# A change to a kernel

A Trainium2 kernel in Tile. Each change is traced through the code before it is run; then its result is given, and at the end why.

## The inputs

From the reference program:

~~~python
D_MODEL = 1024
BATCH = 1
SEQ = 2048
DEPTH = 1
MEM_LEN = 256
HEAD_DIM = 64
CHUNK = 128
A_GROUPS = 4
A_WIDTH = D_MODEL // 2
A_GROUP_W = A_WIDTH // A_GROUPS
SWA_HEADS = 4
SWA_KV_HEADS = 2
SWA_WIDTH = SWA_HEADS * HEAD_DIM
SWA_KV_WIDTH = SWA_KV_HEADS * HEAD_DIM
WINDOW = 128
MEM_HEADS = 4
MEM_WIDTH = MEM_HEADS * HEAD_DIM
MIX_WIDTH = A_WIDTH + SWA_WIDTH + MEM_WIDTH
IN_WIDTH = 2 * A_WIDTH + SWA_WIDTH + 2 * SWA_KV_WIDTH + MEM_WIDTH + MIX_WIDTH
N_BUCKETS = 32
MAX_DISTANCE = 128
EPS = 1e-6
NEG = -1e30
kernel_name = "hymba_gmlp_swa_sink_memxattn_layer"
_drawn_inputs = setup_inputs
def setup_inputs(seed: int = 0) -> dict:
    key = jax.random.key(seed)
    ks = jax.random.split(key, 16)
    f32 = jnp.float32
    x = jax.random.normal(ks[0], (BATCH, SEQ, D_MODEL), f32)
    mem = jax.random.normal(ks[1], (BATCH, MEM_LEN, D_MODEL), f32)
    pre_norm_g = 1.0 + 0.05 * jax.random.normal(ks[2], (DEPTH, D_MODEL), f32)
    post_norm_g = 1.0 + 0.05 * jax.random.normal(ks[3], (DEPTH, D_MODEL), f32)
    mem_norm_g = 1.0 + 0.05 * jax.random.normal(ks[4], (DEPTH, D_MODEL), f32)
    w_in = jax.random.normal(ks[5], (DEPTH, D_MODEL, IN_WIDTH), f32) * D_MODEL ** -0.5
    w_mem_kv = jax.random.normal(ks[6], (DEPTH, D_MODEL, 2 * MEM_WIDTH), f32) * D_MODEL ** -0.5
    v_norm_g = 1.0 + 0.05 * jax.random.normal(ks[7], (DEPTH, A_WIDTH), f32)
    v_norm_b = 0.02 * jax.random.normal(ks[8], (DEPTH, A_WIDTH), f32)
    w_spatial = jax.random.normal(ks[9], (DEPTH, A_GROUPS, CHUNK, CHUNK), f32) * CHUNK ** -0.5
    b_spatial = 1.0 + 0.1 * jax.random.normal(ks[10], (DEPTH, A_GROUPS, CHUNK), f32)
    attn_sinks = 0.5 * jax.random.normal(ks[11], (DEPTH, SWA_HEADS), f32)
    rel_bias = 0.5 * jax.random.normal(ks[12], (N_BUCKETS, SWA_HEADS), f32)
    w_out = jax.random.normal(ks[13], (DEPTH, MIX_WIDTH, D_MODEL), f32) * MIX_WIDTH ** -0.5
    return {"x": x, "mem": mem, "pre_norm_g": pre_norm_g, "post_norm_g": post_norm_g,
            "mem_norm_g": mem_norm_g, "w_in": w_in, "w_mem_kv": w_mem_kv,
            "v_norm_g": v_norm_g, "v_norm_b": v_norm_b, "w_spatial": w_spatial,
            "b_spatial": b_spatial, "attn_sinks": attn_sinks, "rel_bias": rel_bias,
            "w_out": w_out}
def setup_inputs(seed=0):
    import zlib
    import numpy as np
    out = dict(_drawn_inputs(seed))
    spreads = {}
    factors = {'mem_norm_g': 8.0,
     'v_norm_g': 16.544,
     'v_norm_b': 42.891,
     'attn_sinks': 64.0,
     'b_spatial': 5.411,
     'rel_bias': 8.0}
    for name, (base, spread) in spreads.items():
        noise = np.random.default_rng([zlib.crc32(name.encode()), seed]).standard_normal(out[name].shape)
        drawn = base * np.exp(spread * noise) if base else spread * noise
        out[name] = __import__('jax').numpy.asarray(drawn.astype(out[name].dtype))
    for name, factor in factors.items():
        out[name] = (out[name] * factor).astype(out[name].dtype)
    return out
~~~

## The kernel

This version passes the check below. Parts that the changes do not touch are left out, as marked.

~~~python
import math
from contextlib import ExitStack
import concourse.bass as bass
import concourse.tile as tile
from concourse import mybir
from concourse.masks import make_identity
from concourse._compat import with_exitstack
F32 = mybir.dt.float32
F32R = mybir.dt.float32r
AF = mybir.ActivationFunctionType
ALU = mybir.AluOpType
AX = mybir.AxisListType
P = 128
D = 1024
KC = D // P
SEQ = 2048
TS = 512
# ... lines 18 to 25 left out
W_OPS = ("B11", "B21", "B22", "T1", "T2", "T3", "T4")
# ... lines 27 to 56 left out
LAST_SEQ = (("T1", 0), ("B21", 0), ("T1", 1), ("B22", 0), ("B21", 1), ("T1", 2),
            ("B22", 1), ("B21", 2), ("T1", 3), ("B22", 2), ("B21", 3), ("B22", 3))
FIRST_OPS = ("B11", "T2", "T3", "T4")
# ... lines 60 to 68 left out
W_ORDER = ("B11", "T1", "B22", "T3", "T2")
LATE_OPS = ("B21", "T4")
# ... lines 71 to 112 left out
):
    nc = tc.nc
    PSUM = bass.MemoryType.PSUM
    hp = ctx.enter_context(tc.tile_pool(name="hp", bufs=1))
# ... lines 117 to 121 left out
    ps_mm = ctx.enter_context(tc.tile_pool(name="ps_mm", bufs=4, space=PSUM))
# ... lines 123 to 128 left out
    def split(hi, lo, src, lo_engine=None, urgent=False):
        a = nc.scalar.copy(hi, src)
        b = (lo_engine or nc.vector).tensor_tensor(lo, src, f32(hi), ALU.subtract)
# ... lines 132 to 147 left out
    order += [("T2", 0), ("T2", 1)]
    ready = {}
    hs = [hp.tile([P, 2, 4, TS], F32R, name=f"hs{i}") for i in range(4)]
# ... lines 151 to 157 left out
    def at_slot(i, s, k):
        return hs[i][:, s, k] if i < 4 else spare[k // 2][:, s, k % 2 * TS : k % 2 * TS + TS]
    def h(t, s, k):
        return at_slot(H_AT[t][k // 4], s, k % 4)
    def quarter(i, n):
        return hs[i][:, :, 2 * n : 2 * n + 2, :].rearrange("p s k n -> p s (k n)")
# ... lines 164 to 170 left out
    hsum_d = [{n: dram.tile([4, P, TS], F32, name=f"hd_{n}_{p}") for n in ("S1", "S3", "S4")} for p in range(2)]
# ... lines 172 to 180 left out
    def piece_of(op, g, n=1):
        src, c = {"B11": (wst[U_U : U_U + 4], 0), "B21": (wst[U_U : U_U + 4], 1), "B22": (wst[U_Z : U_Z + 4], 1),
                  "T1": (tu_d, 0), "T4": (tu_d, 1), "T3": (tz_d, 0), "T2": (tz_d, 1)}[op]
# ... lines 184 to 245 left out
    def rms_rstd(ss, n, eps, name, tag=""):
        c = ss.shape[-1]
        a = tiny.tile([P, c], F32, tag=f"rs_a{c}", name=f"rsa_{name}")
        nc.vector.tensor_scalar(a, ss, 1.0 / n, eps, ALU.mult, ALU.add)
# ... lines 250 to 252 left out
    def scale_and_shift(st, t):
        twice, apart, spread, rv = (tiny.tile([P, 16], F32, tag=f"v{n}", name=f"v{n}_{t}", bufs=2) for n in ("sum", "dif", "var", "rstd"))
        nc.vector.tensor_tensor(apart, st[:, :, 1], st[:, :, 4], ALU.subtract)
        nc.vector.scalar_tensor_tensor(spread, st[:, :, 2], P * EPS, st[:, :, 5], ALU.add, ALU.add)
        nc.vector.scalar_tensor_tensor(apart, apart, 0.25, apart, ALU.mult, ALU.mult)
        nc.vector.scalar_tensor_tensor(spread, spread, 1.0 / P, apart, ALU.mult, ALU.add)
        nc.gpsimd.tensor_tensor(rv, spread, mhalf, ALU.pow)
        nc.vector.tensor_tensor(twice, st[:, :, 1], st[:, :, 4], ALU.add)
# ... lines 261 to 291 left out
    def next_stats(t):
# ... lines 293 to 303 left out
        def rstd():
            ss = tiny.tile([P, 4], F32, tag="ss", name=f"ss_{t}")
            nc.vector.tensor_tensor(ss, parts[:, 0], parts[:, 1], ALU.add)
# ... lines 307 to 327 left out
    def first_h(xk, k):
        g = g_pre[:, k : k + 1]
        hi = h(0, 0, k)
        if k == 0:
            nc.scalar.mul(hi[:, 0:256], xk[:, 0:256], g)
            nc.vector.tensor_scalar(hi[:, 256:TS], xk[:, 256:TS], g, None, ALU.mult)
        else:
            nc.scalar.mul(hi, xk, g)
        nc.vector.scalar_tensor_tensor(h(0, 1, k), xk, g, f32(hi), ALU.mult, ALU.subtract)
    raw_x = {}
    def load_x(t, ks, tag):
# ... lines 339 to 346 left out
        step = ks[1] - ks[0]
        nc.sync.dma_start(a, xT[t, ks[0] : ks[-1] + 1 : step].rearrange("k p n -> p k n"))
# ... lines 349 to 359 left out
    def group(w, t, tag, pool=None, scaled=True, end=None):
        ps = (pool or ps_mm).tile([P, TS], F32, tag="t" if pool else "mm", name=f"g_{tag}")
        n = 0
        for k in range(KC):
            for wi, hi in ((0, 0), (0, 1), (1, 0)):
                nc.tensor.matmul(ps, w[:, wi, k * P : (k + 1) * P], h(t, hi, k),
# ... lines 366 to 371 left out
        if t == 0 and scaled:
# ... lines 373 to 396 left out
    def bias_constants():
        ad = ps_t.tile([P, 4, P], F32, tag="t", name="ad")
        nc.tensor.matmul(ad, ones, wsp, start=True, stop=True)
        for g in range(4):
            nc.vector.scalar_tensor_tensor(addend[:, g, :], ad[:, g, :], colt[:, 20 + g : 21 + g],
                                           bsp_t[:, g * P : (g + 1) * P], ALU.mult, ALU.add)
# ... lines 403 to 413 left out
    def bias_turned():
        for i in range(2):
            hs = slice(2 * i, 2 * i + 2)
            bt = ps_t.tile([P, 2, 256], F32, tag="t", name=f"bt_{i}")
            nc.tensor.matmul(bt, turn, late["rows"][:, hs, :], start=True, stop=True)
            nc.scalar.copy(bias_0[:, hs, :], bt[:, :, P:])
            nc.vector.tensor_tensor(bias[:, hs, :], bt[:, :, :P], bias_0[:, hs, :], ALU.max)
    MK = cp.tile([P, 4, 2, MEM], F32R, name="MK")
    MV = cp.tile([P, 2, 4, 2, 64], F32R, name="MV")
    def prep_memory():
# ... lines 424 to 434 left out
        mT = lambda s, k: hs[3][:, s, k // 2, k % 2 * MEM : k % 2 * MEM + MEM]
# ... lines 436 to 448 left out
    def project_memory(u):
# ... lines 450 to 452 left out
        for k in range(KC):
            for wi, hi in ((0, 0), (0, 1), (1, 0)):
                nc.tensor.matmul(ps, w[:, wi, k * P : (k + 1) * P], late["mT"](hi, k),
# ... lines 456 to 473 left out
    def turn_values(u):
# ... lines 475 to 477 left out
        hs = slice(2 * (u - 2), 2 * (u - 2) + 2)
        for i in range(2):
            r, hi = late["rstd_mem"][:, i : i + 1], MV[:, i, hs, 0, :]
            nc.scalar.mul(hi, tp[:, i], r)
            nc.vector.scalar_tensor_tensor(MV[:, i, hs, 1, :], tp[:, i], r, f32(hi), ALU.mult, ALU.subtract)
# ... lines 483 to 502 left out
    def window_unit(t, c, S, O, done):
        tag = f"b{t}_{c}"
        first = t == 0 and c == 0
# ... lines 506 to 510 left out
        for kv in range(2):
            hs = slice(2 * kv, 2 * kv + 2)
# ... lines 513 to 517 left out
            if first:
                nc.vector.scalar_tensor_tensor(Lc[:, hs, :P], lg[:, :, P:], scale, bias_0[:, hs, :], ALU.mult, ALU.add)
                continue
            nc.vector.copy_predicated(lg[:, :, P:], earlier[:, None, :].broadcast_to([P, 2, P]), lg[:, :, :P])
            nc.vector.scalar_tensor_tensor(Lc[:, hs, :P], lg[:, :, P:], scale, bias[:, hs, :], ALU.mult, ALU.add)
        nc.vector.tensor_reduce(nm, Lc[:, :, : P + 1], axis=AX.X, op=ALU.max, negate=True)
# ... lines 524 to 534 left out
        if not first:
# ... lines 536 to 542 left out
        terms = [(w, s) for s in range(2) for w in ((1,) if first else (0, 1))]
# ... lines 544 to 550 left out
        for e in range(2):
            nc.vector.tensor_tensor(O[64 * e : 64 * e + 64, :, c * P : (c + 1) * P],
                                    o[0:64, :, e * P : (e + 1) * P], oh[:, :, e * P : (e + 1) * P], ALU.add)
        done()
    pTs = {}
    def memory_unit(t, h, cc, S, O, done):
# ... lines 557 to 566 left out
        nc.vector.tensor_reduce(nm, lg, axis=AX.X, op=ALU.max, negate=True)
# ... lines 568 to 593 left out
        given["vector"] = nc.vector.tensor_tensor(O()[r0 : r0 + 64, h // 2, :], o[0:64, :], oh, ALU.add)
# ... lines 595 to 598 left out
    def silu2(ps, tag, out_tag, bufs):
        G = sp.tile([P, TS], F32, tag=out_tag, name=f"Z_{tag}", bufs=bufs)
        given["scalar"] = nc.scalar.activation(G, ps, AF.Tanh, scale=0.5)
        given["vector"] = nc.vector.scalar_tensor_tensor(G, G, 1.0, ps, ALU.add, ALU.mult)
        return G
    tick, stores_due = [0], []
    def store_later(dst, src, slots=STORE_AFTER):
# ... lines 606 to 614 left out
    def weight_operands(j):
# ... lines 616 to 630 left out
        def difference(new, a, b, at):
            r[new] = r[at]
            for c in (slice(0, 512), slice(512, D)):
                nc.vector.tensor_tensor(r[new][:, c], r[a][:, c], r[b][:, c], ALU.subtract)
        work = [[lambda: operand("B11", "11"), lambda: difference("T1", "12", "11", "11")],
                [lambda: operand("T1", "T1")],
                [lambda: operand("B22", "22"), lambda: difference("T3", "22", "12", "12")],
                [lambda: operand("T3", "T3"), lambda: difference("T2", "22", "T1", "22")],
                [lambda: operand("T2", "T2")],
                [lambda: difference("T4", "21", "T2", "21"), lambda: whole("T4")]]
# ... lines 641 to 689 left out
    def mix(t, g, vg, a):
# ... lines 691 to 693 left out
        nc.vector.scalar_tensor_tensor(a.rearrange("p (a b) -> p a b", a=4), pg, g_v[:, g : g + 1],
                                       addend[:, g, None, :].broadcast_to([P, 4, P]), ALU.mult, ALU.add)
    def set_a(p):
        t0, t1 = 2 * p, 2 * p + 1
        (a, b), (c, d) = H_AT[t0], H_AT[t1]
        places = {"B11": a, "T2": SPARE, "T3": c, "T4": d, "T1": a, "B21": b, "B22": SPARE}
# ... lines 700 to 717 left out
        def product(n, banks, first, then):
# ... lines 719 to 723 left out
            for k in range(4):
                for wi, hi in ((0, 0), (0, 1), (1, 0)):
                    nc.tensor.matmul(banks[g], w[:, wi, k * P : k * P + P], at_slot(places[op], hi, k),
                                     start=first and i == 0, stop=i == 11, skip_group_check=not first)
# ... lines 728 to 730 left out
            then(g, banks[g])
            slot()
        held = {}
# ... lines 734 to 756 left out
        def added(x, bank):
            nc.vector.tensor_tensor(x, bank, x, ALU.add)
# ... lines 759 to 768 left out
        X = [ps_mm.tile([P, TS], F32, tag="mm", name=f"X{g}_{p}") for g in range(4)]
        firsts = (keep_c1, keep_u2, keep_u3, keep_u)
        for n in range(16):
            product(n, X, n < 4, firsts[n // 4])
        Y, Z = {}, {}
        lasts = {"T1": end_z1, "B21": end_u0, "B22": end_z0}
        for n in range(16, 28):
            op, g = SEQ_A[n]
            if op == "T1":
                Y[g] = ps_mm.tile([P, TS], F32, tag="mm", name=f"Y{g}_{p}")
            if op == "B21":
                Z[g] = ps_t.tile([P, TS], F32, tag="t", name=f"Z{g}_{p}")
            product(n, Z if op == "B21" else Y, op != "B22", lasts[op])
    def h_sums(p):
# ... lines 783 to 789 left out
        def whole(name, slot, k, tag, bufs):
            r[name, k] = sp.tile([P, TS], F32, tag=tag, name=f"h{name}_{p}_{k}", bufs=bufs)
            nc.vector.tensor_tensor(r[name, k], f32(at_slot(slot, 0, k)), f32(at_slot(slot, 1, k)), ALU.add)
        def scaled(name, slot, k):
# ... lines 794 to 806 left out
        for k in range(4):
# ... lines 808 to 813 left out
            if p == 0:
                yield steps.pop(0), lambda k=k: scaled("11", a, k)
                yield steps.pop(0), lambda k=k: scaled("12", b, k)
            yield steps.pop(0), lambda k=k: combine("22", "22", "21", k, ALU.add, "S1")
            yield steps.pop(0), lambda k=k: combine("21", "11", "21", k, ALU.subtract, "S3")
            yield steps.pop(0), lambda k=k: combine("11", "22", "11", k, ALU.subtract, None)
            yield steps.pop(0), lambda k=k: combine("12", "12", "11", k, ALU.subtract, "S4")
# ... lines 821 to 824 left out
        yield from ((H_SPARE[p][n], lambda n=n: new_spare(n)) for n in range(2))
        for n, (name, slot, tags) in enumerate((("S3", c, (bcs, e, bcs, e)), ("S1", a, (G, e, G, e)),
                                                ("S4", SPARE, (xk, xk, bcs, xk)))):
# ... lines 828 to 840 left out
    jobs, stages, at = {}, {}, [0]
    def load_operand(op, i):
        for j in range(2):
# ... lines 844 to 847 left out
            nc.sync.dma_start(f32(hs[i][:, :, 2 * j : 2 * j + 2, :]), there.rearrange("p s (k n) -> p s k n", k=2))
    def add_jobs(t, pairs):
        for s, job in pairs:
            assert BASE[t] + s >= at[0], (t, s)
            jobs.setdefault(BASE[t] + s, []).append(job)
    def slot():
        tick[0] += 1
        flush_stores()
        for job in jobs.pop(at[0], []):
            job()
        for stage, f in sorted(stages.pop(at[0], []), key=lambda x: x[0]):
            f()
        at[0] += 1
    def attention(t, SB, SC, O, ZB):
# ... lines 862 to 876 left out
        def stage(first, n):
            if first:
# ... lines 879 to 892 left out
    for t in range(NT):
# ... lines 894 to 898 left out
        if t == 1:
            add_jobs(t, h_sums(0))
            add_jobs(t, [(COPY_SLOT, lambda: nc.sync.dma_start(worw_d["B21"], wst[U_O + 2 : U_O + 4]))])
# ... lines 902 to 905 left out
        if t == 3:
# ... lines 907 to 909 left out
            add_jobs(t, [(Y_WEIGHTS[0], lambda: load_operand("B11", H_AT[3][1])), (Y_WEIGHTS[1], lambda: load_operand("T3", H_AT[2][1]))])
# ... lines 911 to 922 left out
        for j in range(4):
# ... lines 924 to 929 left out
            passes = [(hi, wi, kk) for hi, wi in ((0, 0), (1, 0), (0, 1)) for kk in range(2)]
# ... lines 931 to 934 left out
            for n, (i, hi, wi, kk) in enumerate(steps):
                nc.tensor.matmul(vps[i], h(t, hi, 2 * j + kk)[:, i * P : (i + 1) * P],
                                 w[:, wi, kk * 512 : (kk + 1) * 512],
                                 start=(j == 0 and (hi, wi, kk) == passes[0]),
                                 stop=(j == 3 and (hi, wi, kk) == passes[-1]))
# ... lines 940 to 976 left out
        if t == 0:
            late["mT"] = next(prep)
        ps = group(weight_unit(U_K, t), t, f"k{t}", ps_t)
        for kv in range(2):
            src = ps[64 * kv : 64 * kv + 64, :]
            split(KK[0:64, kv, 0, P:], KK[0:64, kv, 1, P:], src)
            nc.scalar.copy(KK[64:128, kv, :, P:], f32(KK[0:64, kv, :, P:]))
        if t < NT - 1:
            nc.gpsimd.tensor_copy(carry, f32(KK[:, :, :, TS:]))
        slot()
        if t == 0:
            late["mT"] = next(prep)
        def values():
            tp = ps_t.tile([P, 4, 2, 64], F32, tag="t", name=f"svt_{t}")
            for c in range(4):
                nc.tensor.transpose(tp[:, c].rearrange("p a b -> p (a b)"), svs[:, c * P : (c + 1) * P], ident)
            split(SV[:, 1:5, :, 0, :], SV[:, 1:5, :, 1, :], tp)
        add_jobs(t, [(VALUES[t], values)])
        q0 = group(weight_unit(U_Q, t), t, f"q{t}_0", scaled=False)
        SB, SC, O, ZB = [split_heads(q0, f"q{t}_0", "S0")], [], {}, {}
        slot()
        if t == 0:
            bias_constants()
            bias_turned()
        attention(t, SB, SC, O, ZB)
        def slotted(u, tag, scaled=True):
            return group(weight_unit(u, t), t, tag, scaled=scaled)
        if t == 0:
            memory_along()
            project_memory(0)
        SB.append(split_heads(slotted(U_Q + 1, f"q{t}_1", False), f"q{t}_1", "S1"))
        slot()
        for i in range(2):
            if t == 0:
                project_memory(1 + i)
            SC.append(split_heads(slotted(U_MQ + i, f"mq{t}_{i}", False), f"mq{t}_{i}", f"S{2 + i}"))
            slot()
        if t == 0:
            project_memory(3)
        def gate_bc(i):
            ps = slotted(U_Z + 4 + i, f"z{t}_{4 + i}")
            ZB[i] = silu2(ps, f"z{t}_{4 + i}", *(("a", 3) if i > 1 else ("ZB", 2)))
            slot()
        for i in range(4):
            gate_bc(i)
        if t % 2:
            set_a(t // 2)
        assert at[0] == BASE[t] + N_SLOTS[t], (t, at)
    assert not stages and not jobs and not aside, (stages, jobs)
    tick[0] += STORE_AFTER
    T2 = [weight_unit("T2", j) for j in range(2)]
    unused = [w for w in ring if all(w is not x for x in T2)][0]
    flush_stores(True)
    phase.close()
    p2 = ctx.enter_context(tc.tile_pool(name="p2", bufs=1))
    tiny2 = ctx.enter_context(tc.tile_pool(name="tiny2", bufs=2))
    gpost_bc = p2.tile([P, D], F32, name="gpost_bc")
    mhalf2 = tiny2.tile([P, 4], F32, tag="mhalf2", name="mhalf2", bufs=1)
    nc.vector.memset(mhalf2, -0.5)
    def rows(w):
        return lambda s, k: w[:, s, k, :]
    def pieces(ws):
        return lambda s, k: ws[k // 2][:, s, (k % 2) * 512 : (k % 2) * 512 + 512]
    def slot_rows(i):
        return lambda s, k: at_slot(i, s, k)
    ctx.enter_context(tc.manual_schedule(engines={getattr(mybir.EngineType, e) for e in ("PE", "SP", "DVE", "Activation", "Pool")}))
    lo, hi = slice(0, 512), slice(512, D)
    yraw, yops, held = {}, {}, {}
    PLACES = ({"11": 0, "12": 1, "21": 2, "22": 3, "S3": 4}, {"11": 1, "12": 0, "21": 2, "22": 3, "S1": 4})
    def load_y(n, p):
        yraw[n, p] = p2.tile([P, 4, TS], F32, tag=f"y{PLACES[p][n]}", name=f"y{n}_{p}")
        src = yd[2 * p + int(n[0]) - 1, 4 * (int(n[1]) - 1) : 4 * int(n[1])]
        nc.sync.dma_start(yraw[n, p], src.rearrange("k p n -> p k n"))
    def combine(new, a, op, b, p, half, into=None):
        ks = slice(2 * half, 2 * half + 2)
        if (new, p) not in yraw:
            yraw[new, p] = yraw[into, p] if into else p2.tile([P, 4, TS], F32, tag=f"y{PLACES[p][new]}", name=f"y{new}_{p}")
        nc.vector.tensor_tensor(yraw[new, p][:, ks], yraw[a, p][:, ks], yraw[b, p][:, ks], op)
    y_halves = [p2.tile([P, 2, 2, TS], F32R, name=f"yop_{i}") for i in range(3)]
    y_halves.append(unused.rearrange("p s (k n) -> p s k n", k=2))
# ... lines 1057 to 1064 stand in the diff
        nc.scalar.copy(yops[name, p][half][:, 0], yraw[name, p][:, 2 * half : 2 * half + 2])
    def rest(name, p, half):
        w = yops[name, p][half]
        nc.vector.tensor_tensor(w[:, 1], yraw[name, p][:, 2 * half : 2 * half + 2], f32(w[:, 0]), ALU.subtract)
    def squares(o, c, ss, col):
        junk = p2.tile([P, 512], F32, tag="junk", name="junk")
        nc.scalar.activation(junk, o[:, c], AF.Square, accum_out=ss[:, col : col + 1])
    def times_g(o, c):
        nc.vector.tensor_tensor(o[:, c], o[:, c], gpost_bc[:, c], ALU.mult)
    n_xr = [0]
    def residual_load(t, m):
        if n_xr[0] % 4 == 3:
            xr = p2.tile([P, D], F32, tag="xr", name=f"xr_{t}_{m}")
        else:
            xr = raw_tile(f"xr_{t}_{m}")
        n_xr[0] += 1
        nc.sync.dma_start(xr, x[t * TS + m * P : t * TS + (m + 1) * P, :])
        held["xr", t, m] = xr
    def residual_pair(t, m, place):
        xr = p2.tile([P, 2, D], F32, tag=f"y{place}", name=f"xr_{t}_{m}")
        rows2 = x[t * TS + m * P : t * TS + (m + 2) * P]
        nc.sync.dma_start(xr, rows2.rearrange("(i p) d -> p i d", i=2))
        held["xr", t, m], held["xr", t, m + 1] = xr[:, 0], xr[:, 1]
    def first_half(ss_of, p, m, col):
        s = ss_of[p][m][:, col : col + 1]
        nc.vector.tensor_scalar(s, s, 1.0 / D, EPS, ALU.mult, ALU.add)
    def row_scale(ss, col, t, m):
        a = tiny2.tile([P, 1], F32, tag="a1", name=f"a1_{t}_{m}", bufs=4)
        nc.vector.scalar_tensor_tensor(a, ss[:, col : col + 1], 1.0 / D, ss[:, 1 - col : 2 - col], ALU.mult, ALU.add)
        r = tiny2.tile([P, 1], F32, tag="r1", name=f"r1_{t}_{m}", bufs=4)
        nc.gpsimd.tensor_tensor(r, a, mhalf2[:, 0:1], ALU.pow)
        held["r", t, m] = r
    def rows_end(o, t, m, c=slice(0, D)):
        xr = held["xr", t, m]
        held["out", t, m] = into = xr if t < 2 else o
        nc.vector.scalar_tensor_tensor(into[:, c], o[:, c], held["r", t, m], xr[:, c], ALU.mult, ALU.add)
    def rows_out(t, m, c=slice(0, D), queue=None):
        (queue or nc.sync).dma_start(out[t * TS + m * P : t * TS + (m + 1) * P, c], held["out", t, m][:, c])
    work = {}
    def at(step, f, *args):
        work.setdefault(step, []).append((f, args))
    A, B = {}, {"T2": pieces(T2), "B11": slot_rows(1), "T3": slot_rows(3)}
    def place_half(i, s, j):
        return spare[j][:, s] if i == SPARE else quarter(i, j)[:, s]
    def weights(op, i):
        B[op] = slot_rows(i)
        if op not in LATE_OPS:
            load_operand(op, i)
            return
        for j in range(2):
            nc.sync.dma_start(f32(place_half(i, 1, j)), worw_d[op][j])
    def weights_rounded(i, j):
        nc.scalar.copy(place_half(i, 0, j), f32(place_half(i, 1, j)))
    def weights_rest(i, j):
        lower = place_half(i, 1, j)
        nc.vector.tensor_tensor(lower, f32(lower), f32(place_half(i, 0, j)), ALU.subtract)
    def late_weights(op, i, s, *steps):
        at(s, weights, op, i)
        for j, step in enumerate(steps):
            at(step, weights_rounded, i, j)
            at(step, weights_rest, i, j)
    def y_split(name, p, *steps):
        for n, s in enumerate(steps):
            at(s, rounded, name, p, n)
            at(s, rest, name, p, n)
    def y_sum(new, a, op, b, p, into, *steps):
        for n, s in enumerate(steps):
            at(s, combine, new, a, op, b, p, n, into)
    at(0, load_y, "12", 0)
    late_weights("B21", SPARE, 0, 3, 4)
    at(0, load_y, "11", 0)
    at(0, load_y, "21", 0)
    at(1, load_y, "22", 0)
    at(1, lambda: nc.sync.dma_start(gpost_bc, gpost.broadcast_to([P, D])))
    at(4, weights, "T1", 0)
    late_weights("T4", 2, 8, 17, 18)
    at(10, weights, "B22", 1)
    y_split("12", 0, 5, 6)
    y_sum("S3", "11", ALU.subtract, "21", 0, None, 6, 7)
    y_split("S3", 0, 9, 10)
    y_sum("S1", "21", ALU.add, "22", 0, "21", 9, 10)
    y_split("S1", 0, 12, 13)
    y_sum("S2", "22", ALU.subtract, "S3", 0, "S3", 11, 12)
    y_sum("S4", "12", ALU.subtract, "S2", 0, "12", 14, 15)
    y_split("22", 0, 16, 17)
    y_split("S4", 0, 20, 21)
    at(9, load_y, "12", 1)
    at(14, load_y, "21", 1)
    at(18, load_y, "22", 1)
# ... lines 1154 to 1162 stand in the diff
    y_split("S2", 1, 36, 37)
# ... lines 1164 to 1170 stand in the diff
        at(s + 1, lambda: rows_out(t, m))
# ... lines 1172 to 1190 stand in the diff
                f(*args)
            else:
                work.setdefault(step, []).append((f, args))
    def product(a, w, banks, first):
        for m in range(4):
            n = 0
            for k in range(4):
                for s, v in ((0, 0), (0, 1), (1, 0)):
                    nc.tensor.matmul(banks[m], a(s, k)[:, m * P : (m + 1) * P], w(v, k),
                                     start=first and n == 0, stop=n == 11, skip_group_check=not first)
                    n += 1
            yield m
# ... lines 1203 to 1215 stand in the diff
        ob = osb[p] = [p2.tile([P, D], F32, tag=f"ob{m}", name=f"ob{m}_{p}") for m in range(4)]
# ... lines 1217 to 1233 stand in the diff
                    o, cs = keep[p, name]
                    nc.scalar.copy(o[m][:, cs], c)
                do_work(step, True)
# ... lines 1237 to 1243 stand in the diff
                        nc.vector.tensor_tensor(o[:, cs], c, o[:, cs], ALU.add)
# ... lines 1245 to 1272 stand in the diff
    n_buckets, max_distance, window = 32, 128, 128
    dist = 255 - np.arange(383)
    n = np.maximum(dist, 0)
    exact = n_buckets // 2
    large = exact + (np.log(np.maximum(n, 1) / exact) / np.log(max_distance / exact)
                     * (n_buckets - exact)).astype(np.int32)
    bucket = np.where(n < exact, n, np.minimum(large, n_buckets - 1))
    valid = (dist >= 0) & (dist < window)
    hot = np.zeros((n_buckets + 1, 383), np.float32)
    hot[bucket[valid], np.nonzero(valid)[0]] = 1.0
    hot[n_buckets, ~valid] = NEG
    return hot
def kernel(**inputs):
    import numpy as np
    import concourse.bacc as bacc
    from concourse.bass_utils import run_bass_kernel_spmd
    a = {k: np.asarray(v) for k, v in inputs.items()}
    x = a["x"][0]
    mem = a["mem"][0]
    w_in, w_mem, w_out = a["w_in"][0], a["w_mem_kv"][0], a["w_out"][0]
    def by_rows(w):
        return w.reshape(KC, P, w.shape[1]).transpose(1, 0, 2)
    def channels(w, c0):
        return by_rows(w[:, c0 : c0 + P]).reshape(P, D)
    def row_pairs(w, c0, j):
        return by_rows(w[:, c0 : c0 + 512])[:, 2 * j : 2 * j + 2].reshape(P, D)
    units = [row_pairs(w_in, 512, j) for j in range(4)]
    units += [channels(w_in, c) for c in (1408, 1280, 1024, 1152, 1536, 1664)]
    units += [channels(w_in, 1792 + P * i) for i in range(8)]
    units += [channels(w_in, P * i) for i in range(4)]
    units += [row_pairs(w_out, 512 * hf, j) for hf in range(2) for j in range(4)]
    units += [channels(w_mem, P * i) for i in range(4)]
    def column(v):
        return v.reshape(-1, P).T
    arrays = {
        "x": x,
        "xT": x.reshape(NT, TS, KC, P).transpose(0, 2, 3, 1),
        "mem": mem,
        "memT": by_rows(mem.T),
        "wst": np.stack(units),
        "cols": np.concatenate([column(a["pre_norm_g"][0]), column(a["mem_norm_g"][0]),
                                column(a["v_norm_g"][0]), column(a["v_norm_b"][0])], axis=1),
        "gpost": a["post_norm_g"],
        "wspT": a["w_spatial"][0].transpose(2, 0, 1),
        "bsp": a["b_spatial"].reshape(1, 512),
        "sinks": a["attn_sinks"],
        "rel": np.concatenate([a["rel_bias"], np.ones((1, 4), a["rel_bias"].dtype)]),
        "hot": _bucket_pattern(),
    }
    arrays = {f"in_{k}": np.ascontiguousarray(arrays[k]) for k in _ORDER}
    nc = bacc.Bacc("TRN2", target_bir_lowering=False, num_devices=1, dynamic_dma_scratch_size=SCRATCH)
    args = [nc.dram_tensor(n, v.shape, mybir.dt.from_np(v.dtype), kind="ExternalInput").ap()
            for n, v in arrays.items()]
    args.append(nc.dram_tensor("out", (SEQ, D), F32, kind="ExternalOutput").ap())
    with tile.TileContext(nc, schedule_with_timeline_sim=True) as tc:
        kernel_body(tc, *args)
    r = run_bass_kernel_spmd(nc, [arrays], core_ids=[0])
    return r.results[0]["out"].reshape(1, SEQ, D)
~~~

## The check

Each version is built for the chip and then run in the instruction-level simulator with its race detector on. The run must end, and the outputs must be finite and agree with the reference within bounds. A version can fail by a data race, a semaphore race, a deadlock, NaN or inf, wrong values, a read of memory that it has not written, or a refusal by the build. The simulator fills memory that was never written with NaN and refuses most reads of bytes that still belong to an earlier tile. Tile gives a tile its slot at its first write; tiles of one tag take their slots in the order in which the code first writes them, while other ready work may be reordered; a deadlock over slots is found when the kernel is built.

## Change 1, to the kernel above

~~~diff
--- before.py
+++ after.py
@@ -1057,8 +1057,8 @@
     n_yops = [0]
     def rounded(name, p, half):
         if half == 0:
-            if p == 1 and name in ("12", "S4"):
-                yops[name, p] = [hs[2 if name == "12" else 0][:, :, 2 * n : 2 * n + 2, :] for n in range(2)]
+            if p == 1 and name == "S4":
+                yops[name, p] = [hs[0][:, :, 2 * n : 2 * n + 2, :] for n in range(2)]
             else:
                 yops[name, p] = y_halves[2 * (n_yops[0] % 2) :][:2]
                 n_yops[0] += 1
@@ -1154,9 +1154,9 @@
     at(22, load_y, "11", 1)
     at(28, weights, "B11", 1)
     at(40, weights, "B22", 1)
-    y_split("22", 1, 24, 25)
-    y_sum("S1", "21", ALU.add, "22", 1, None, 24, 25)
-    y_split("S1", 1, 28, 29)
+    y_sum("S1", "21", ALU.add, "22", 1, None, 22, 23)
+    y_split("S1", 1, 24, 25)
+    y_split("12", 1, 28, 29)
     y_sum("S3", "11", ALU.subtract, "21", 1, "21", 30, 31)
     y_split("11", 1, 32, 33)
     y_sum("S2", "S1", ALU.subtract, "11", 1, "S1", 32, 33)
@@ -1164,7 +1164,7 @@
     y_sum("S4", "12", ALU.subtract, "S2", 1, "S2", 38, 39)
     y_split("S3", 1, 40, 41)
     y_split("S4", 1, 42, 43)
-    y_split("12", 1, 34, 35)
+    y_split("22", 1, 44, 45)
     osa, osb, ssa, ssb = ([[None] * 4, [None] * 4] for _ in range(4))
     def end_of(rows_of, ss_of, p, t, m, s):
         at(s, lambda: rows_end(rows_of[p][m], t, m))
@@ -1172,19 +1172,20 @@
     for m in range(4):
         at(19 + m, first_half, ssb, 0, m, 1)
         at(19 + m, first_half, ssa, 0, m, 0)
-        at(50 + m, first_half, ssa, 1, m, 1)
+        at(41 + m, first_half, ssa, 1, m, 0)
+        at(48 + m, first_half, ssb, 1, m, 1)
     for m in range(4):
         at(19 + m, residual_load, 1, m)
         end_of(osb, ssb, 0, 1, m, 26 + m)
-        at(30 + m, residual_load, 0, m)
-        end_of(osa, ssa, 0, 0, m, (34, 35, 36, 37)[m])
-        end_of(osb, ssb, 1, 3, m, 49 + m)
+        at(29 + m, residual_load, 0, m)
+        end_of(osa, ssa, 0, 0, m, 31 + m)
+        end_of(osa, ssa, 1, 2, m, 49 + m)
         if m < 2:
-            end_of(osa, ssa, 1, 2, m, 53 + m)
-    for s, t, m, i in ((37, 3, 0, 3), (39, 3, 2, 1), (43, 2, 0, 2), (47, 2, 2, 4)):
+            end_of(osb, ssb, 1, 3, m, 53 + m)
+    for s, t, m, i in ((37, 2, 0, 1), (40, 2, 2, 0), (43, 3, 0, 2), (47, 3, 2, 4)):
         at(s, residual_pair, t, m, i)
-    at(55, lambda: rows_end(osa[1][2], 2, 2, hi))
-    at(55, rows_out, 2, 2, hi)
+    at(55, lambda: rows_end(osb[1][2], 3, 2, hi))
+    at(55, rows_out, 3, 2, hi)
     def do_work(step, now):
         for f, args in work.pop(step, []):
             if (f in (rounded, weights_rounded)) == now:
@@ -1203,13 +1204,13 @@
     def y_rows(name, p):
         if p == 0 and name in ("11", "S2"):
             return slot_rows(0 if name == "11" else 2)
-        if p == 1 and name in ("12", "S4"):
-            return slot_rows(2 if name == "12" else 0)
+        if p == 1 and name == "S4":
+            return slot_rows(0)
         w = yops[name, p]
         return lambda s, k: w[k // 2][:, s, k % 2]
     steps_of = ((("11", "B11"), ("S2", "T2"), ("12", "B21"), ("S3", "T3"), ("S1", "T1"), ("22", "T4"), ("S4", "B22")),
-                (("22", "T4"), ("S1", "T1"), ("11", "B11"), ("S2", "T2"), ("S3", "T3"), ("S4", "B22"), ("12", "B21")))
-    step, put_off = 0, []
+                (("S1", "T1"), ("12", "B21"), ("11", "B11"), ("S2", "T2"), ("S3", "T3"), ("S4", "B22"), ("22", "T4")))
+    step = 0
     for p in range(2):
         ta, tb = 2 * p, 2 * p + 1
         oa = osa[p] = [p2.tile([P, D], F32, tag=f"oa{m}", name=f"oa{m}_{p}") for m in range(4)]
@@ -1217,17 +1218,17 @@
         sa = ssa[p] = [tiny2.tile([P, 2], F32, tag=f"ssa{m}", name=f"ssa{m}_{p}") for m in range(4)]
         sb = ssb[p] = [tiny2.tile([P, 2], F32, tag=f"ssb{m}", name=f"ssb{m}_{p}") for m in range(4)]
         keep = {(0, "11"): (oa, lo), (0, "S2"): (oa, hi), (0, "S3"): (ob, hi),
-                (1, "22"): (ob, lo), (1, "S1"): (ob, hi), (1, "11"): (oa, lo), (1, "S2"): (oa, hi)}
+                (1, "S1"): (ob, hi), (1, "12"): (oa, lo), (1, "S2"): (oa, hi)}
         ends = {(0, "12"): ((oa, sa, lo),), (0, "S1"): ((ob, sb, hi),), (0, "22"): ((ob, sb, lo),), (0, "S4"): ((oa, sa, hi),),
-                (1, "S3"): ((ob, sb, hi), (ob, sb, lo)), (1, "S4"): ((oa, sa, hi),), (1, "12"): ((oa, sa, lo),)}
+                (1, "11"): ((oa, sa, lo),), (1, "S3"): ((ob, sb, hi),), (1, "S4"): ((oa, sa, hi),), (1, "22"): ((ob, sb, lo),)}
         X = Y = None
         for name, w in steps_of[p]:
-            first = name in ("11", "12", "S1") or (p, name) == (1, "22")
-            if name in ("12", "S1"):
+            first = name in ("11", "12", "S1")
+            if name == "S1" or (p, name) == (0, "12"):
                 Y = [ps_mm.tile([P, 512], F32, tag="mm", name=f"Y{m}_{p}_{name}") for m in range(4)]
             elif first:
                 X = [ps_t.tile([P, 512], F32, tag="t", name=f"X{m}_{p}_{name}") for m in range(4)]
-            banks = Y if name in ("12", "S1", "S4") else X
+            banks = Y if name in ("S1", "S4") or (p, name) == (0, "12") else X
             for m in product(y_rows(name, p), B[w], banks, first):
                 c = banks[m]
                 if (p, name) in keep:
@@ -1237,7 +1238,7 @@
                 scaled = []
                 for os, ss, cs in ends.get((p, name), ()):
                     o = os[m]
-                    if (p, name) == (0, "22"):
+                    if name == "22":
                         squares(c, slice(0, 512), ss[m], 0)
                         nc.vector.tensor_tensor(o[:, cs], c, gpost_bc[:, cs], ALU.mult)
                     else:
@@ -1245,28 +1246,17 @@
                         squares(o, cs, ss[m], int(cs is hi))
                         scaled.append((o, cs))
                 do_work(step, False)
-                def scales(p=p, name=name, m=m, ta=ta, tb=tb, sa=sa, sb=sb, scaled=scaled):
-                    if (p, name) == (1, "S3"):
-                        first_half(ssb, 1, m, 1)
-                    if (p, name) in ((0, "22"), (1, "S3")):
-                        row_scale(sb[m], 0, tb, m)
-                    elif (p, name) == (0, "S4"):
-                        row_scale(sa[m], 1, ta, m)
-                    elif (p, name) == (1, "12"):
-                        row_scale(sa[m], 0, ta, m)
-                    for o, cs in scaled:
-                        times_g(o, cs)
-                for f in put_off:
-                    f()
-                put_off = [scales]
-                if (p, name) != (1, "S3"):
-                    scales()
-                    put_off = []
+                if name == "22":
+                    row_scale(sb[m], 0, tb, m)
+                elif name == "S4":
+                    row_scale(sa[m], 1, ta, m)
+                for o, cs in scaled:
+                    times_g(o, cs)
                 step += 1
     assert not work
     for m, c, q in ((2, lo, nc.scalar), (3, hi, nc.sync), (3, lo, nc.scalar)):
-        rows_end(osa[1][m], 2, m, c)
-        rows_out(2, m, c, q)
+        rows_end(osb[1][m], 3, m, c)
+        rows_out(3, m, c, q)
 _ORDER = ["x", "xT", "mem", "memT", "wst", "cols", "gpost", "wspT", "bsp", "sinks", "rel", "hot"]
 def _bucket_pattern():
     import numpy as np
~~~

### Trace

1. The diff, hunk by hunk.
 - `rounded`: p=1 "12" moves from `hs[2]` to the rotating `y_halves`; "S4" stays on `hs[0]`.
 - `y_sum`/`y_split` of p=1: S1 summed at 22,23 and split at 24,25; "12" split at 28,29; "22" split at 44,45.
 - `first_half` for p=1: `ssa` col 0 at 41+m, `ssb` col 1 at 48+m.
 - Residual loads and row ends move; `residual_pair` tags are y1, y0, y2, y4 at 37, 40, 43, 47; t=2 ends before t=3.
 - `y_rows` follows `rounded`. `steps_of[1]` becomes S1, 12, 11, S2, S3, S4, 22.
 - `keep`, `ends`, bank choice (tags "mm" and "t"), the `row_scale` branches, removal of `put_off`, and the tail on `osb[1]`.

2. Step numbers. p=0 is unchanged: 11 0-3, S2 4-7, 12 8-11, S3 12-15, S1 16-19, 22 20-23, S4 24-27. p=1: S1 28-31, 12 32-35, 11 36-39, S2 40-43, S3 44-47, S4 48-51, 22 52-55. A step's matmuls are emitted before its `do_work`, because `product` yields after them.

3. Does the p=1 arithmetic still give four quadrants? S1 starts Y, and ob hi = S1. "12" starts an X, and oa lo = P12. "11" starts a second X (it is in `first` and not the Y case), and its end adds it: oa lo = P11+P12. S2 accumulates onto that X, and oa hi = P11+P_S2. S3 accumulates, and ob hi = X + S1. S4 accumulates on Y, and oa hi = Y + (P11+P_S2). "22" lands on X = P11+P_S2+P_S3+P22 and goes to ob lo. These match the four p=0 sums, so the algebra holds.

4. PSUM. New Y{m} at 28+m take the four "mm" slots whose last p=0 access is in S4 at 24+m. X for "12" at 32+m follows the p=0 X, finished at 23. X for "11" at 36+m follows `nc.scalar.copy(o[m][:, cs], c)` at 32+m if the "t" slots rotate by four; the `ps_t` line is left out, but every earlier X is finished by then. Flags: `start=first and n == 0` on 12, 11 and S1; the others add with `start` false. The Trainium skill's PSUM page states that a start matmul clears a whole bank's bits. Each X or Y tile is a full 2 KiB bank, so no other group is disturbed between 28 and 51.

5. Is a `y_halves` pair rewritten before its product has read it? Allocation count n: p=0 12 n0 (0,1), S3 n1 (2,3), S1 n2 (0,1), 22 n3 (2,3), S4 n4 (0,1). p=1: S1 n5 at 24 pair (2,3), last reader p=0 22 at 23. "12" n6 at 28 (0,1), last reader S4 at 27. "11" n7 at 32 (2,3), last reader S1 at 31. S2 n8 at 36 (0,1), reader 12 ended 35. S3 n9 at 40 (2,3), reader 11 ended 39. "22" n10 at 44 (0,1), reader S2 ended 43. Each rewrite comes one step after the final read, and each new operand is complete before its product. `yops["12", 1]` exists from 28, before `y_rows` asks at 32.

6. Weights. T1 in `hs[0]` (`at(4, weights, "T1", 0)`) is read at 28-31; S4 overwrites `hs[0]` at 42,43. B21 lies in SPARE and is read at 32-35. B11 loads into `hs[1]` at 28, after B22's p=0 use ended at 27, and is read at 36-39; B22 reloads at 40 and is read at 48-51. T4 lies in `hs[2]` and is now needed until 55; that is exactly why "12" left `hs[2]`, and no printed line writes it after 18. T3 in `hs[3]` and the T2 ring tiles keep their contents.

7. Raw y tiles. S1 at 22 opens tag y4; the p=0 y4 tile (S3, then S2) was last read by S4's sum at 15. Its inputs 21 and 22 were loaded at 14 and 18. S2 overwrites S1's tile at 32,33, after S1's split at 25. S3 overwrites "21" at 30,31, after S1's sum at 23. S4 overwrites S2 at 38,39, after the split at 37. "11" loads at 22 and is read at 30-33. "12" is read until 39, "22" until 45.

8. Residual tags. y1 at 37: "11" ends at 33. y0 at 40: "12" ends at 39. y2 at 43: S3's split ends at 41. y4 at 47: S4's split ends at 43. y3 is never reused. Each old tile has its last accessor earlier in program order, so no slot cycle arises.

9. Do p=1 outputs overwrite p=0 rows too early (tags oa, ob in `p2`, one buffer)? New oa[m] is first written at 32+m; the old one is last read by `rows_end` at 31+m, in a `do_work` one step before. m=0: 31 then 32; m=3: 34 then 35. New ob[m] is first written at 28+m; the old is read at 26+m. For t<2 the result goes into `xr`, so the store does not hold oa or ob.

10. `residual_load(0, m)` at 29+m. (0,3) takes tag "xr" at 32; (1,3) ends at 29 and is stored at 30. The body of `raw_tile` is left out, but (1,0..2) are stored at 27, 28, 29, before 29, 30, 31. `do_work` at 29 handles the (0,0) load when the store of (1,0) is already issued. Row ends for (0,m) at 31+m follow their loads by two steps.

11. Statistics. sa col 0 is written by "11" at 36+m and halved at 41+m; col 1 by S4 at 48+m, then `row_scale(sa[m], 1, ta, m)`. sb col 1 by S3 at 44+m, halved at 48+m; col 0 by "22" at 52+m from the bank, then `row_scale(sb[m], 0, tb, m)`. Each column gets one `1/D`, EPS once.

12. "r1" has 4 buffers. p=0: r(0,0) at 24 needs r(1,0), read at 26. Could that stall for ever? The pow sits on gpsimd, while Vector's work up to 26 needs only r(1,0), which precedes it on gpsimd; r(0,0) is first needed at 31. No cycle, even with the row end pulled from 34 to 31. p=1: r(2,m) at 48+m follows reads at 31+m; r(3,m) at 52+m follows reads at 49+m. "a1" tiles are read by the pow directly.

13. Ends. `rows_end(2, m)` at 49+m follows `row_scale` at 48+m and stores at 50+m. t=3: m=0,1 at 53,54, stored 54,55; m=2 hi at 55 after `row_scale` at 54; the tail does m=2 lo and m=3 in halves. All 16 row blocks are written once. The last work key is 55, so `assert not work` holds. `squares(c, ...)` and the product with `gpost_bc` each take one PSUM input, legal on ScalarE and VectorE.

14. Removing `put_off` drops no wait: it only delayed instructions, and `times_g` still follows `squares` on the same tile.

15. Weighing: every new read has an earlier writer, and every reused slot has its last accessor before it. The riskiest access is the oa[m] reuse at 32+m, closed by `end_of(osa, ssa, 0, 0, m, 31 + m)`; next is T4 in `hs[2]` held to 55, closed by dropping "12" from `hs[2]`. The forecast is a pass.

Verdict before the run: it passes the check (chance of passing: 92 in 100).

### Result

The version passed the check.

## Why change 1 passed

A near version deadlocked:

~~~text
DeadlockException: Deadlock detected!
Tile oa0_1_6462 (needed by I-6567, InstTensorCopy from kernel.py::1236) is waiting for a slot of tag 'oa0' of pool 'p2' (bufs=1); all of that tag's slots are held by oa0_0_5906.
If the tiles on a line above must be live at the same time, raise bufs= for their tag or give some of them another tag.
  line 1317, in kernel: with tile.TileContext(nc, schedule_with_timeline_sim=True) as tc:
~~~

From that version to this one:

~~~diff
--- before.py
+++ after.py
@@ -1178,6 +1178,6 @@
         at(19 + m, residual_load, 1, m)
         end_of(osb, ssb, 0, 1, m, 26 + m)
-        at(30 + m, residual_load, 0, m)
-        end_of(osa, ssa, 0, 0, m, (34, 35, 36, 37)[m])
+        at(29 + m, residual_load, 0, m)
+        end_of(osa, ssa, 0, 0, m, 31 + m)
         end_of(osa, ssa, 1, 2, m, 49 + m)
         if m < 2:
~~~

The place most likely to break was the single buffer per row of tag `oa{m}`. Moving "12" ahead of "11" makes `(1, "12"): (oa, lo)` the first writer of the new oa tiles, at steps 32 to 35. In the kernel before the change that writer was "11", at 36 to 39, so old row ends at `(34, 35, 36, 37)[m]` were early enough.

The near version kept those steps. Its message names `oa0_1_6462`, needed by I-6567 (InstTensorCopy), waiting on `oa0_0_5906`: the copy `nc.scalar.copy(o[m][:, cs], c)` at 32 needs a slot whose last reader is `rows_end` at 34. The message does not name the rest of the cycle. Likely it is this: under `manual_schedule`, ScalarE's `rounded("11")` at 32 stands behind the copy, VectorE's `rest("11")` at 32 needs it, and `rows_end` at 34 stands behind that.

Here `end_of(osa, ssa, 0, 0, m, 31 + m)` puts each last read one step before the copy (31 before 32, 34 before 35), and `at(29 + m, residual_load, 0, m)` issues the residual two steps before that read. For t below 2 the result goes into `xr`, so the store does not hold oa. The rule, from the code's `bufs=1` pool and the message: the old tile's last reader must not stand behind the new tile's first writer.

On a chip. No chip run of this version is shown, and a pass in the simulator leaves that open.

The trace in hindsight. Step 9 decided it, with the right pairs: 31 then 32, 34 then 35. There are two slips. Step 11 says "halved at 41+m" (and the same at 48+m), but `first_half` multiplies by `1.0 / D` and adds EPS; that step's own close has it right. Step 15 says that "every reused slot has its last accessor before it", which step 12 contradicts: r(0,0) takes the slot of r(1,0) at 24, while r(1,0) is read at 26, and it is step 12's argument about the engines that rules out a cycle there. The other recounted numbers hold, including the `y_halves` rotation of step 5 and the r1 reuse of step 12, where r(1,0) is read at 26 and r(0,0) not needed before 31. Step 4 rests on the left-out `ps_t` line and step 10 on the left-out body of `raw_tile`; the pass settles both for the simulator.

To carry over. When products are reordered over single-buffered output tiles in a manual schedule, recompute the step of the new first write for each row, and check that the old tile's last reader is issued before it and not behind work that waits on that writer or on what stands behind it on its engine.
